# A change to a kernel

A Trainium2 kernel in raw Bass. Each change is traced through the code before it is run; then its result is given, and at the end why.

## The inputs

From the reference program:

~~~python
D_MODEL = 1024
BATCH = 1
SEQ = 2048
DEPTH = 2
BLOCK = 128
MLA_HEADS = 6
MLA_Q_RANK = 192
MLA_KV_RANK = 128
MLA_NOPE = 64
MLA_ROPE = 32
MLA_V = 64
DIFF_HEADS = 4
DIFF_QK = 32
DIFF_V = 64
SWA_HEADS = 6
SWA_KV_HEADS = 2
SWA_DIM = 64
WINDOW = 128
W_MLA = MLA_HEADS * MLA_V
W_DIFF = DIFF_HEADS * DIFF_V
W_SWA = SWA_HEADS * SWA_DIM
D_MIX = W_MLA + W_DIFF + W_SWA
IN_SIZES = (MLA_Q_RANK, MLA_KV_RANK, MLA_ROPE,
            DIFF_HEADS * 2 * DIFF_QK, DIFF_HEADS * 2 * DIFF_QK, W_DIFF,
            W_SWA, SWA_KV_HEADS * SWA_DIM, SWA_KV_HEADS * SWA_DIM,
            D_MIX)
D_IN = sum(IN_SIZES)
REL_BUCKETS = 32
REL_MAX_DIST = 128
BIAS_HEADS = DIFF_HEADS + SWA_HEADS
ROPE_THETA = 10000.0
DEEPNORM_ALPHA = (2 * DEPTH) ** 0.25
DEEPNORM_BETA = (8 * DEPTH) ** -0.25
kernel_name = "hymba_style_mla_diff_swa_encoder"
_drawn_inputs = setup_inputs
def setup_inputs(seed: int = 0) -> dict:
    key = jax.random.key(seed)
    ks = jax.random.split(key, 14)
    f32 = jnp.float32
    nrm = lambda k, shape, sc: jax.random.normal(k, shape, f32) * sc
    return {
        "x": nrm(ks[0], (BATCH, SEQ, D_MODEL), 1.0),
        "w_in": nrm(ks[1], (DEPTH, D_MODEL, D_IN), D_MODEL ** -0.5),
        "mla_q_norm": 1.0 + nrm(ks[2], (DEPTH, MLA_Q_RANK), 0.02),
        "mla_kv_norm": 1.0 + nrm(ks[3], (DEPTH, MLA_KV_RANK), 0.02),
        "mla_w_uq": nrm(ks[4], (DEPTH, MLA_Q_RANK, MLA_HEADS * (MLA_NOPE + MLA_ROPE)), MLA_Q_RANK ** -0.5),
        "mla_w_ukv": nrm(ks[5], (DEPTH, MLA_KV_RANK, MLA_HEADS * (MLA_NOPE + MLA_V)), MLA_KV_RANK ** -0.5),
        "diff_lambda": nrm(ks[6], (DEPTH, 4, DIFF_QK), 0.1),
        "diff_subln": 1.0 + nrm(ks[7], (DEPTH, DIFF_V), 0.02),
        "swa_sink": nrm(ks[8], (DEPTH, SWA_HEADS), 0.5),
        "rel_bias": nrm(ks[9], (REL_BUCKETS, BIAS_HEADS), 0.3),
        "w_out": nrm(ks[10], (DEPTH, D_MIX, D_MODEL), DEEPNORM_BETA * D_MIX ** -0.5),
        "ln_g": 1.0 + nrm(ks[11], (DEPTH, D_MODEL), 0.02),
        "ln_b": nrm(ks[12], (DEPTH, D_MODEL), 0.02),
    }
def setup_inputs(seed=0):
    import zlib
    import numpy as np
    out = dict(_drawn_inputs(seed))
    spreads = {}
    factors = {'mla_q_norm': 8.0,
     'mla_kv_norm': 8.0,
     'mla_w_uq': 3.834,
     'mla_w_ukv': 3.647,
     'diff_lambda': 8.0,
     'diff_subln': 8.0,
     'swa_sink': 64.0,
     'rel_bias': 4.791}
    for name, (base, spread) in spreads.items():
        noise = np.random.default_rng([zlib.crc32(name.encode()), seed]).standard_normal(out[name].shape)
        drawn = base * np.exp(spread * noise) if base else spread * noise
        out[name] = __import__('jax').numpy.asarray(drawn.astype(out[name].dtype))
    for name, factor in factors.items():
        out[name] = (out[name] * factor).astype(out[name].dtype)
    return out
~~~

## The kernel

This version passes the check below. Parts that the changes do not touch are left out, as marked.

~~~python
import math
from contextlib import ExitStack
import numpy as np
import concourse.bass as bass
from concourse import mybir
ALU = mybir.AluOpType
ACT = mybir.ActivationFunctionType
F32 = mybir.dt.float32
F32R = mybir.dt.float32r
AX = mybir.AxisListType
ds = bass.ds
DEPTH = 2
# ... lines 13 to 16 left out
NB = SEQ // P
CH = 512
NCH = SEQ // CH
MLA_HEADS, Q_RANK, KV_RANK, NOPE, ROPE, DV = 6, 192, 128, 64, 32, 64
DIFF_HEADS, DIFF_QK = 4, 32
SWA_HEADS, SWA_KV, SWA_DIM, WINDOW = 6, 2, 64, 128
# ... lines 23 to 39 left out
O_ROWS, SUMS = 4, 4
# ... lines 41 to 64 left out
        psum = top.enter_context(nc.psum_tensor("psum", [P, 8, 512], F32))
# ... lines 66 to 83 left out
def stage(shared, name):
    nc = shared[0]
    ctx = ExitStack()
    used = []
    def sem(n):
        used.append(nc.alloc_semaphore(f"{name}_{n}"))
        return used[-1]
    def clear():
        nc.clear_and_free_semaphores(used)
        nc.all_engine_barrier()
    ctx.callback(clear)
    sb = lambda n, shape, dt=F32: ctx.enter_context(nc.sbuf_tensor(f"{name}_{n}", shape, dt))
    two = lambda n: [sem(f"{n}{b}") for b in range(2)]
    return ctx, sb, sem, two
def carried(shared, layer, ahead):
    nc = shared[0]
    sb = lambda n, shape, dt=F32: ahead.enter_context(nc.sbuf_tensor(f"carry{layer}_{n}", shape, dt))
# ... lines 101 to 110 left out
    carry = {
# ... lines 112 to 120 left out
        "rot_a": pair[:, 0, :], "rot_b": pair[:, 1, :], "o_out": pair,
# ... lines 122 to 137 left out
    def clear():
        nc.clear_and_free_semaphores(list(sems.values()))
        nc.all_engine_barrier()
# ... lines 141 to 147 left out
def load_latent_stack(sp, h, q_a, k_a, q_b, k_b, q_rest, loaded, mq_d, mk_d, kr_d):
    K = NOPE + ROPE
# ... lines 150 to 160 left out
def input_projection(shared, layer, carry, c_ident, x, w_in, w_lat, w_val, q_norm, kv_norm, w_uq, w_uk, w_uv, c_rope, c_rope_tok,
                     raw_d, split_d, mq_d, mk_d, kr_d, v_d):
    nc, top, ident, ident_r, ones, psum = shared
# ... lines 164 to 167 left out
    KR, KS = slice(Q_RANK, Q_RANK + ROPE), slice(Q_RANK + ROPE, 2 * P)
    CKV = slice(2 * P, 3 * P)
# ... lines 170 to 220 left out
    with ctx:
# ... lines 222 to 244 left out
        GROUPS = [(wl_hi, wl_lo, w_lat, 0, 0), (wl_hi, wl_lo, w_lat, 1, 1), (wv_hi, wv_lo, w_val, 0, 2),
# ... lines 246 to 274 left out
        def use_bank(u, rows=slice(0, P)):
# ... lines 276 to 292 left out
        with nc.Block() as block:
            @block.sync
            def _(sp):
# ... lines 296 to 311 left out
                def load_group(n):
                    hi, lo, src, part, piece = GROUPS[n]
                    sp.dma_start(pieces[piece], src[layer, :, PIECE * part:PIECE * (part + 1)]
                                 ).then_inc(piece_loaded[piece], 16)
                def store_latent(c, part):
                    at = slice(c * CH, (c + 1) * CH)
# ... lines 318 to 344 left out
                def store_tile(g):
                    t = g % N_TILES
                    at = slice(g // N_TILES * HALF, (g // N_TILES + 1) * HALF)
# ... lines 348 to 352 left out
                    rows = slice((t - N_RAW) * P, (t - N_RAW + 1) * P)
# ... lines 354 to 376 left out
                for hf in range(2):
# ... lines 378 to 393 left out
                    for t in range(N_TILES):
# ... lines 395 to 401 left out
                        elif g + WSLOTS + 1 < 2 * N_TILES:
# ... lines 403 to 421 left out
            def _(pool):
# ... lines 423 to 430 left out
                def turn(c, n):
                    rows = slice(0, P) if n == 0 else slice(0, 2 * ROPE)
# ... lines 433 to 444 left out
                for hf in range(2):
                    for b in range(hf * HB, (hf + 1) * HB):
# ... lines 447 to 453 left out
                        elif b % HB in (5, 6):
# ... lines 455 to 468 left out
            def _(pe):
# ... lines 470 to 508 left out
                def tile(g):
# ... lines 510 to 517 left out
                    elif t >= 2:
# ... lines 519 to 531 left out
                def sweep(n):
# ... lines 533 to 537 left out
                    elif n >= 2:
# ... lines 539 to 547 left out
                for hf in range(2):
                    for b in range(hf * HB, (hf + 1) * HB):
                        at = slice(b % HB * P, (b % HB + 1) * P)
# ... lines 551 to 598 left out
            def _(act):
                def x_high(b):
                    at = slice(b % HB * P, (b % HB + 1) * P)
# ... lines 602 to 605 left out
                def latent(c, part):
                    def high(kind, n):
                        s = slot_of["lat", c, kind, n]
                        act.wait_ge(out_stored[s], stored_before["lat", c, kind, n])
                        rows = slice(0, P)
                        if kind == "turn":
                            act.wait_ge(rot_sum, 2 * c + n + 1)
                            if n == 1:
                                rows = slice(0, 2 * ROPE)
# ... lines 615 to 641 left out
                def group(n):
                    hi, lo, src, part, piece = GROUPS[n]
                    act.wait_ge(piece_loaded[piece], 16 if n < 3 else 32)
                    nc.scalar.activation(hi[:, 4 * part:4 * part + 4, :].rearrange("p k n -> p (k n)"), pieces[piece],
# ... lines 646 to 649 left out
                for hf in range(2):
                    for b in range(hf * HB, (hf + 1) * HB):
# ... lines 652 to 683 left out
                        at = slice(b % 4 * P, (b % 4 + 1) * P)
# ... lines 685 to 709 left out
            def _(dve):
                def x_low(b):
                    at = slice(b % HB * P, (b % HB + 1) * P)
# ... lines 713 to 715 left out
                def latent(c):
# ... lines 717 to 727 left out
                    nc.vector.tensor_tensor(rot_a[:, :], use_bank(u), rope[:, 0, :], ALU.mult).then_inc(rot_cut, 1)
                    dve.wait_ge(use_psum, u + 2)
                    nc.vector.tensor_tensor(rot_b[:, :], use_bank(u + 1), rope[:, 1, :], ALU.mult).then_inc(rot_cut, 1)
# ... lines 731 to 735 left out
                    first, second = slice(0, 2 * ROPE), slice(2 * ROPE, P)
                    nc.vector.tensor_tensor(rot_a[first, :], use_bank(u, first), rope[first, 0, :], ALU.mult
                                            ).then_inc(rot_cut, 1)
                    nc.vector.tensor_tensor(rot_b[first, :], use_bank(u, second), rope[second, 1, :], ALU.mult
                                            ).then_inc(rot_cut, 1)
                def group(n):
                    hi, lo, src, part, piece = GROUPS[n]
                    flat = lambda w: w[:, 4 * part:4 * part + 4, :].rearrange("p k n -> p (k n)")
                    dve.wait_ge(group_hi, n + 1)
                    nc.vector.tensor_tensor(flat(lo), pieces[piece], flat(hi), ALU.subtract).then_inc(group_lo, 1)
# ... lines 746 to 757 left out
                for hf in range(2):
                    for b in range(hf * HB, (hf + 1) * HB):
# ... lines 760 to 770 left out
                        nc.vector.tensor_tensor(c_tok[:, e, KR], psum[:, LAT, KR], rope_tok[:, 0, b, :], ALU.mult
                                                ).then_inc(key_cut, 1)
                        nc.vector.tensor_tensor(c_tok[:, e, KS], psum[:, LAT, KS], rope_tok[:, 1, b, :], ALU.mult
# ... lines 774 to 779 left out
                        nc.vector.tensor_scalar(c_tok[:, e, 0:Q_RANK], psum[:, LAT, 0:Q_RANK], inv[:, b, 0:1], None,
                                                ALU.mult)
                        nc.vector.tensor_scalar(c_tok[:, e, CKV], psum[:, LAT, CKV], inv[:, b, 1:2], None, ALU.mult
# ... lines 783 to 785 left out
                        if b == 2:
                            for n, (hi, lo, raw, gain, src) in enumerate(UPS):
                                dve.wait_ge(u_hi, n + 1)
                                nc.vector.scalar_tensor_tensor(lo, raw, gain, hi, ALU.mult, ALU.subtract).then_inc(u_lo, 1)
# ... lines 790 to 793 left out
                        at = slice(b % 4 * P, (b % 4 + 1) * P)
# ... lines 795 to 821 left out
def load_diff_head(sp, h, q_op, k_op, v_op, band, loaded, v_loaded, split_d, v_d, band_d, side_d, block_d):
    inc = lambda dst, src: sp.dma_start(dst.bitcast(F32), src).then_inc(loaded, 16)
    for m in range(2):
        row = h * (2 * DIFF_QK) + m * DIFF_QK
        key_row = row + (T_DK - T_DQ) * P
        for r, (pq, pk) in enumerate(((0, 0), (1, 0), (0, 1))):
            at = slice(r * DIFF_QK, (r + 1) * DIFF_QK)
# ... lines 829 to 835 left out
def latent_attention(shared, layer, tables, carry, lam_vecs, split_d, band_d, side_d, block_d,
                     mq_d, mk_d, kr_d, v_d, o_d):
    nc, top, ident, ident_r, ones, psum = shared
    ctx, sb, sem, two = stage(shared, f"mla{layer}")
    K, H = NOPE + ROPE, MLA_HEADS
    HALF = SEQ // 2
    UNITS, STEPS = 2 * H, 2 * H * NB
    QB = HALF // P
    LEAD, LAG, RING = 4, 2, 6
    S0, A0, PV, AUX = 0, 4, 6, 7
    Z_AT, M_AT, T_AT = 5, NB - LEAD + 1, 8
    DRAIN = Z_AT + 1
    LAST = UNITS - 1
    carry, carry_sems = carry
    o_out, q_rest, k_rest, row_max, neg_max, m_rows = (
        carry[n] for n in ("o_out", "q_rest", "k_rest", "row_max", "neg_max", "m_rows"))
    o_stored = [carry_sems[f"o_stored{b}"] for b in range(2)]
    swept, maxed, negated, m_turned, m_copied = (
        carry_sems[n] for n in ("swept", "maxed", "negated", "m_turned", "m_copied"))
    with ctx:
# ... lines 856 to 859 left out
        o_raw = sb("o_raw", [P, 2, CH])
        v_loaded = two("v_loaded")
        a_loaded, s_loaded, m_loaded = ([carry_sems[n], sem(f"{n}1")] for n in ("a_loaded", "s_loaded", "m_loaded"))
        scored, exped, pool_added, pv_done, pv_copied, z_psum, o_ready = (
            sem(n) for n in ("scored", "exped", "pool_added", "pv_done", "pv_copied", "z_psum", "o_ready"))
        inverted, dve_added = sem("inverted"), sem("dve_added")
# ... lines 866 to 894 left out
        with nc.Block() as block:
            @block.sync
            def _(sp):
# ... lines 898 to 900 left out
                def load(h):
                    b = h % 2
                    load_latent_leads(sp, h, q_a[b], k_a[b], a_loaded[b], mq_d, mk_d, kr_d)
                    load_latent_stack(sp, h, q_a[b], k_a[b], q_b[b], k_b[b], q_rest, s_loaded[b], mq_d, mk_d, kr_d)
                    load_v(h)
                def store(u):
                    h, c = u // 2, u % 2
                    sp.wait_ge(o_ready, u + 1)
                    dst = o_d[h * DV:(h + 1) * DV, c * HALF:(c + 1) * HALF].rearrange("d (a n) -> a d n", n=CH)
                    for a in range(2):
                        sp.dma_start(dst[a], o_out[a * DV:(a + 1) * DV, u % 2, :]).then_inc(o_stored[u % 2], 16)
                load_v(0)
                if tables:
                    for dst, src in ((onehot[:, :], c_onehot), (table[:, :], rel_bias), (scales[:, :], c_scales),
# ... lines 915 to 920 left out
                load(1)
                if tables:
# ... lines 923 to 927 left out
                                     ).then_inc(skewed, 16)
                    sp.wait_ge(skewed, 16 * BIAS_HEADS)
                    for h in range(BIAS_HEADS):
                        row = skew_d[h, P - 1:P - 1 + P * (REL_W - 1)].rearrange("(p n) -> p n", p=P)
                        sp.dma_start(tiles[:, h, :], row[:, 0:3 * P]).then_inc(toeplitz, 16)
                for u in range(UNITS):
                    store(u)
                    if tables and u == 4:
                        sp.wait_ge(masked, SWA_HEADS)
                        sp.dma_start(band_f_d.rearrange("h p n -> p h n"), tiles[:, DIFF_HEADS:BIAS_HEADS, :]
                                     ).then_inc(t_stored, 16)
                        sp.wait_ge(tiles_hi_ready, 1)
# ... lines 940 to 944 left out
                    if u == LAST - 3:
                        if tables:
                            sp.wait_ge(t_stored, 16 * 3)
                            for b in range(2):
                                sp.wait_ge(side_stored[b], 16 * (DIFF_HEADS + 1))
                        load_diff_head(sp, 0, carry["q_op"], carry["k_op"], carry["v_op"], carry["band"],
                                       carry_sems["loaded"], carry_sems["v_loaded"], split_d, v_d, band_d, side_d, block_d)
                        sp.dma_start(carry["vecs"][:, :, :], lam_vecs[layer:layer + 1].rearrange("o a n -> o (a n)")
                                     .partition_broadcast(P)).then_inc(carry_sems["lam_loaded"], 16)
                    if u % 2 == 1 and u // 2 + 2 < H:
                        sp.wait_ge(pv_done, (u + 1) * NB)
                        load(u // 2 + 2)
            @block.tensor
            def _(pe):
                def sweep(g):
                    u, qb, n = g // SWEEPS, g % SWEEPS // NCH, g % NCH
                    h, c = u // 2, u % 2
                    b = h % 2
# ... lines 963 to 965 left out
                    at = slice(c * HALF + qb * P, c * HALF + (qb + 1) * P)
                    nc.tensor.matmul(psum[:, sweep_bank(g), :], q_a[b][0:K, at], k_a[b][0:K, n * CH:(n + 1) * CH],
                                     start=True, stop=True).then_inc(swept, 1)
                def turn_max(u):
                    pe.wait_ge(negated, u + 1)
                    if u >= 2:
                        pe.wait_ge(inverted, u - 1)
                    nc.tensor.transpose(psum[0:QB, AUX, 0:P], neg_max[:, u % 2, :], ident[:, :]).then_inc(m_turned, 1)
                def scores(s):
                    u, kb = s // NB, s % NB
                    h, c = u // 2, u % 2
                    b = h % 2
                    if kb == 0 and c == 0:
# ... lines 979 to 981 left out
                    keys = slice(kb * P, (kb + 1) * P)
                    for m, (k_, q_) in enumerate(((k_a, q_a), (k_b, q_b))):
                        for a in range(2):
                            at = slice(c * HALF + a * CH, c * HALF + (a + 1) * CH)
# ... lines 986 to 989 left out
                def rest(s):
                    u, kb = s // NB, s % NB
                    h, c = u // 2, u % 2
                    if kb == 0:
# ... lines 994 to 997 left out
                    for a in range(2):
                        rows = slice(a * NOPE, a * NOPE + ROPE + 1)
                        last = nc.tensor.matmul(psum[:, S0 + 2 * (s % 2) + a, :], k_rest[rows, kb * P:(kb + 1) * P],
                                                q_rest[rows, h % 2, c, :], start=False, stop=True)
                    last.then_inc(scored, 1)
                def product(s):
                    u, kb = s // NB, s % NB
                    b = u // 2 % 2
                    if kb == 0:
                        pe.wait_ge(v_loaded[b], 16 * (u // 4 + 1))
                        if u >= 1:
                            pe.wait_ge(pv_copied, u)
                    pe.wait_ge(exped, s + 1)
                    for a in range(2):
                        last = nc.tensor.matmul(psum[a * DV:(a + 1) * DV, PV, :], v_op[:, b, kb, :],
                                                probs[:, s % RING, a * CH:(a + 1) * CH],
                                                start=(kb == 0), stop=(kb == NB - 1))
                    last.then_inc(pv_done, 1)
                def total(u):
                    pe.wait_ge(pool_added, (u + 1) * (NB - 1))
                    if u == LAST:
                        pe.wait_ge(dve_added, NB - 1)
                    if u >= 1:
                        pe.wait_ge(inverted, u)
                    if u + 1 < UNITS:
                        pe.wait_ge(m_copied, u + 2)
                    for a in range(2):
                        last = nc.tensor.matmul(psum[a * DV:(a + 1) * DV, AUX, :], ones[:, 0:DV],
                                                sum_pool[:, u % 2, a * CH:(a + 1) * CH], start=True, stop=True)
                    last.then_inc(z_psum, 1)
                for s in range(STEPS + DRAIN):
                    u, kb = s // NB, s % NB
                    if s < STEPS:
                        scores(s)
                        if tables and s == T_AT:
                            pe.wait_ge(t_loaded, 16 * 9)
                            pe.wait_ge(m_copied, 1)
                            nc.tensor.matmul(psum[0:BIAS_HEADS, AUX, 0:REL_W], table[:, :], onehot[:, :], start=True,
                                             stop=True).then_inc(rel_psum, 1)
                        if kb == M_AT and u + 1 < UNITS:
# ... lines 1038 to 1047 left out
                    if kb == Z_AT and u >= 1:
                        total(u - 1)
            @block.scalar
            def _(act):
                def shift(u):
                    act.wait_ge(m_turned, u + 1)
                    nc.scalar.activation(m_rows[:, u % 2, :], psum[0:QB, AUX, 0:P], ACT.Copy).then_inc(m_copied, 1)
# ... lines 1055 to 1057 left out
                        row = a * NOPE + ROPE
                        act.dma_start(q_rest[row:row + 1, h % 2, c, :].bitcast(F32),
                                      m_rows[a * QB // 2:(a + 1) * QB // 2, u % 2, :].bitcast(F32)
                                      ).then_inc(m_loaded[u % 2], 16)
                def raw_out(u):
                    act.wait_ge(pv_done, NB * (u + 1))
                    if u >= 2:
                        act.wait_ge(o_ready, u - 1)
                    nc.scalar.activation(o_raw[:, u % 2, :], psum[:, PV, :], ACT.Copy).then_inc(pv_copied, 1)
                for s in range(STEPS + LAG + 1):
                    u, kb = s // NB, s % NB
                    if kb == LAG and u >= 1:
                        raw_out(u - 1)
                    if s < STEPS:
                        act.wait_ge(scored, s + 1)
                        if s >= RING:
                            old = s - RING
                            act.wait_ge(pv_done, old + 1)
                            act.wait_ge(pool_added, added_with(old))
                            if old // NB == LAST:
# ... lines 1078 to 1081 left out
                    if kb == M_AT and u + 1 < UNITS:
                        shift(u + 1)
                    if tables and s == T_AT:
                        act.wait_ge(rel_psum, 1)
                        nc.scalar.activation(by_rel[:, :], psum[0:BIAS_HEADS, AUX, 0:REL_W], ACT.Copy, scale=scales[:, 0:1]
# ... lines 1087 to 1100 left out
            def _(pool):
                done = 0
                for u in range(UNITS):
                    mine = slice(0, CH if u == LAST else HALF)
                    acc = sum_pool[:, u % 2, mine]
                    if u >= 2:
                        pool.wait_ge(z_psum, u - 1)
                    for n, kb in enumerate(range(1, NB)):
                        s = u * NB + kb
# ... lines 1110 to 1126 left out
            def _(dve):
# ... lines 1128 to 1132 left out
                def negate(u):
                    dve.wait_ge(maxed, SWEEPS * (u + 1))
                    if u >= 2:
                        dve.wait_ge(m_turned, u - 1)
                    nc.vector.tensor_reduce(neg_max[:, u % 2, :], row_max[:, u % 2, :, :], AX.X, ALU.max, negate=True
                                            ).then_inc(negated, 1)
                def divide(u):
                    dve.wait_ge(z_psum, u + 1)
                    dve.wait_ge(pv_copied, u + 1)
                    if u >= 2:
                        dve.wait_ge(o_stored[u % 2], 32 * (u // 2))
                    nc.vector.reciprocal(o_out[:, u % 2, :], psum[:, AUX, :]).then_inc(inverted, 1)
                    dve.wait_ge(inverted, u + 1)
                    nc.vector.tensor_tensor(o_out[:, u % 2, :], o_raw[:, u % 2, :], o_out[:, u % 2, :], ALU.mult
                                            ).then_inc(o_ready, 1)
                def add_last(kb):
                    acc = sum_pool[:, LAST % 2, CH:HALF]
                    s = LAST * NB + kb
                    dve.wait_ge(exped, s + 1)
                    start = acc
                    if kb == 1:
                        dve.wait_ge(z_psum, LAST - 1)
                        start = probs[:, LAST * NB % RING, CH:HALF]
                    else:
                        dve.wait_ge(dve_added, kb - 1)
                    nc.vector.tensor_tensor(acc, start, probs[:, s % RING, CH:HALF], ALU.add).then_inc(dve_added, 1)
                for s in range(STEPS + DRAIN + 2):
                    u, kb = s // NB, s % NB
                    if s < STEPS and kb == M_AT and u + 1 < UNITS:
                        negate(u + 1)
                    if s + NB + LEAD < STEPS:
                        for g in range(2):
                            maximum(2 * (s + NB + LEAD) + g)
                    if tables and s == T_AT + 1:
                        dve.wait_ge(t_loaded, 16 * 9)
                        for h in range(DIFF_HEADS):
                            nc.vector.tensor_scalar(far_acc[:, h, :], sides[:, 0, :], far[:, 0, h:h + 1], None, ALU.mult
                                                    ).then_inc(chain, 1)
                            dve.wait_ge(chain, 2 * h + 1)
                            nc.vector.scalar_tensor_tensor(far_acc[:, h, :], sides[:, 1, :], far[:, 1, h:h + 1],
                                                           far_acc[:, h, :], ALU.mult, ALU.add).then_inc(chain, 1)
# ... lines 1174 to 1176 left out
                        nc.vector.tensor_scalar(far_acc[:, :, :], far_acc[:, :, :], rows[:, 0:1], None, ALU.mult
                                                ).then_inc(chain, 1)
                        dve.wait_ge(chain, 2 * DIFF_HEADS + 2)
                        nc.vector.scalar_tensor_tensor(side_b[:, :, :], far_hi[:, :, :], rows[:, 1:2], far_acc[:, :, :],
                                                       ALU.mult, ALU.add).then_inc(by_block, 1)
                    if tables and s == 2 * NB:
                        dve.wait_ge(toeplitz, 16 * BIAS_HEADS)
                        nc.vector.tensor_copy(tiles_hi[:, :, :], tiles[:, 0:DIFF_HEADS, :]).then_inc(tiles_hi_ready, 1)
                    if kb == Z_AT + 1 and u >= 1:
                        divide(u - 1)
                    if u == LAST and kb:
                        add_last(kb)
def diff_attention(shared, layer, carry, split_d, v_d, band_d, side_d, block_d, o_d, totals):
    nc, top, ident, ident_r, ones, psum = shared
    ctx, sb, sem, two = stage(shared, f"diff{layer}")
    H = DIFF_HEADS
    UNITS, GROUPS = H * NB, H * NB // 2
# ... lines 1194 to 1201 left out
    with ctx:
# ... lines 1203 to 1219 left out
        o_stored = two("o_stored")
        lam_chain, dots_ready, dots_exp = (sem(n) for n in ("lam_chain", "dots_ready", "dots_exp"))
        scored, maxed, shifted, exped, summed, inverted, ratio_ready = (
            sem(n) for n in ("scored", "maxed", "shifted", "exped", "summed", "inverted", "ratio_ready"))
        act_scaled, times_ratio, mixed, turn_done, copied, pv_done, odd_out, o_ready = (
            sem(n) for n in ("act_scaled", "times_ratio", "mixed", "turn_done", "copied", "pv_done", "odd_out", "o_ready"))
# ... lines 1226 to 1228 left out
        with nc.Block() as block:
            @block.sync
            def _(sp):
                def load(h):
                    b = h % 2
                    load_diff_head(sp, h, q_op[b], k_op[b], v_op[b], band[b], loaded[b], v_loaded[b], split_d, v_d,
                                   band_d, side_d, block_d)
                def store(h):
                    b, row = h % 2, (MLA_HEADS + h) * DV
                    sp.wait_ge(o_ready, (h + 1) * (NB // 2))
                    sp.dma_start(o_d[row:row + DV, :], o_head[:, b, :]).then_inc(o_stored[b], 16)
                load(1)
                for h in range(H):
                    store(h)
                    if h + 2 < H:
                        load(h + 2)
                    if h == H - 2:
                        for part in range(2):
                            rows = slice((T_SK - T_DQ) * P, (T_SK - T_DQ) * P + SWA_KV * SWA_DIM)
# ... lines 1248 to 1255 left out
                            rows = slice((T_SQ - T_DQ) * P, (T_SQ - T_DQ) * P + SWA_HEADS * SWA_DIM)
# ... lines 1257 to 1259 left out
                for b in range(2):
                    sp.wait_ge(carry_sems[f"o_stored{b}"], 16 * 2 * MLA_HEADS)
                    sp.wait_ge(o_stored[b], 16 * H // 2)
# ... lines 1263 to 1267 left out
            def _(pe):
                def scores(n, m, half):
                    h, qb = n // NB, n % NB
                    b, at = h % 2, slice(qb * P, (qb + 1) * P)
# ... lines 1272 to 1290 left out
                def turns(n, c):
                    if not 0 <= n < UNITS:
# ... lines 1293 to 1296 left out
                    for k in range(4):
                        kb = 4 * c + k
                        last = nc.tensor.transpose(psum[:, TURN, k * P:(k + 1) * P],
                                                   probs[:, n % DEEP, kb * P:(kb + 1) * P], ident[:, :])
                    last.then_inc(turn_done, 1)
                def products(n, place):
# ... lines 1303 to 1306 left out
                    if chunk == 0 and g >= 1:
                        pe.wait_ge(o_ready, g)
                    pe.wait_ge(copied, 4 * (2 * g + 1) + chunk + 1)
                    for kb in range(4 * chunk, 4 * chunk + 4):
                        e = kb % 2
                        last = nc.tensor.matmul(psum[e * DV:(e + 1) * DV, PV, 0:2 * P], v_op[b][:, kb, :],
                                                turned[:, g % 2, kb, :], start=(kb < 2), stop=(kb >= NB - 2))
                    if chunk == 3:
                        last.then_inc(pv_done, 1)
                for n in range(UNITS + DRAIN + 2):
                    on = n < UNITS
# ... lines 1318 to 1335 left out
            def _(act):
# ... lines 1337 to 1353 left out
                def copy(n, c):
                    if not 0 <= n < UNITS:
                        return
                    act.wait_ge(turn_done, 4 * n + c + 1)
                    if n >= 4:
                        act.wait_ge(pv_done, n // 2 - 1)
                    dst, src = copy_args(n, c)
                    nc.scalar.activation(dst, src, ACT.Copy).then_inc(copied, 1)
                def odd_half(g):
                    if not 0 <= g < GROUPS:
                        return
                    act.wait_ge(pv_done, g + 1)
                    if g >= 2:
                        act.wait_ge(o_ready, g - 1)
# ... lines 1368 to 1370 left out
                for n in range(UNITS + DRAIN + 2):
                    on = n < UNITS
# ... lines 1373 to 1376 left out
                    if 1 <= n <= UNITS:
# ... lines 1378 to 1383 left out
            def _(pool):
                for n in range(UNITS):
                    pool.wait_ge(ratio_ready, n + 1)
                    second, third = probs1[:, n % DEEP1, CH:HALF], probs1[:, n % DEEP1, HALF:SEQ]
                    nc.gpsimd.tensor_tensor(second, second, ratio[:, n % 2:n % 2 + 1].broadcast_to([P, HALF - CH]),
                                            ALU.mult).then_inc(times_ratio, 1)
# ... lines 1390 to 1393 left out
                    nc.gpsimd.tensor_tensor(third, third, ratio[:, n % 2:n % 2 + 1].broadcast_to([P, HALF]), ALU.mult
# ... lines 1395 to 1398 left out
                pool.wait_ge(o_ready, (H - 1) * (NB // 2))
                pool.wait_ge(mixed, 2 * UNITS)
                nc.gpsimd.memset(carry["keys_lo"][SWA_DIM:P].bitcast(F32), 0.0).then_inc(carry_sems["zeroed"], 1)
            @block.vector
            def _(dve):
# ... lines 1404 to 1407 left out
                def to_shift(n, m):
# ... lines 1409 to 1411 left out
                    nc.vector.tensor_scalar(shift[:, n % 2, m:m + 1], row_max[:, n % 2, m, 0:1],
                                            row_max[:, n % 2, m, 1:2], -DIFF_SCALE, ALU.max, ALU.mult
                                            ).then_inc(shifted, 1)
                def ratios(n):
                    if not 0 <= n < UNITS:
# ... lines 1417 to 1422 left out
                    nc.vector.reciprocal(inv1[:, n % 2:n % 2 + 1], totals[:, 1, qb, h:h + 1]).then_inc(inverted, 1)
                    dve.wait_ge(inverted, n + 1)
                    if n >= 2:
                        dve.wait_ge(times_ratio, 2 * (n - 1))
                    nc.vector.tensor_scalar(ratio[:, n % 2:n % 2 + 1], inv1[:, n % 2:n % 2 + 1],
                                            totals[:, 0, qb, h:h + 1], dots[:, 0:1], ALU.mult, ALU.mult
                                            ).then_inc(ratio_ready, 1)
                def copy(n, c):
                    if not 0 <= n < UNITS:
                        return
                    dve.wait_ge(turn_done, 4 * n + c + 1)
                    if n >= 4:
                        dve.wait_ge(pv_done, n // 2 - 1)
                    dst, src = copy_args(n, c)
                    nc.vector.tensor_copy(dst, src).then_inc(copied, 1)
                def output(g):
# ... lines 1439 to 1442 left out
                    if at == 0 and h >= 2:
                        dve.wait_ge(o_stored[h % 2], 16 * (h // 2))
                    nc.vector.tensor_tensor(o_head[:, h % 2, at:at + 2 * P], psum[0:DV, PV, 0:2 * P],
                                            odd[:, g % 2, :], ALU.add).then_inc(o_ready, 1)
                dve.wait_ge(lam_loaded, 16)
                for a in range(2):
                    nc.vector.tensor_tensor(prod[:, a, :], vecs[:, 2 * a, :], vecs[:, 2 * a + 1, :], ALU.mult
# ... lines 1450 to 1458 left out
                for n in range(UNITS + DRAIN + 2):
                    on = n < UNITS
# ... lines 1461 to 1473 left out
def early_output(shared, layer, carry, ahead):
# ... lines 1475 to 1487 left out
    names = ["w_loaded", "g_loaded", "o_loaded", "consts"] + [f"o_stored{b}" for b in range(O_ROWS)]
    sems = {n: nc.alloc_semaphore(f"early{layer}_{n}") for n in names}
    def clear():
        nc.clear_and_free_semaphores(list(sems.values()))
        nc.all_engine_barrier()
    ahead.callback(clear)
    return early, carry[1] | sems
def window_attention(shared, layer, early, sink, split_d, v_d, band_f_d, raw_d, w_out, subln, c_pairs, o_d):
    nc, top, ident, ident_r, ones, psum = shared
# ... lines 1497 to 1500 left out
    H = SWA_HEADS
    DEEP, ROWS = 3, O_ROWS
# ... lines 1503 to 1508 left out
    o_stored = [shared_sems[f"o_stored{b}"] for b in range(ROWS)]
    with ctx:
        v_op = sb("v_op", [P, SWA_KV, NB, DV])
        band = sb("band", [P, H, 3 * P])
        sinks = sb("sinks", [P, H])
        neg_sinks = sb("neg_sinks", [P, H])
        probs = sb("probs", [P, DEEP, H, 3 * P])
        turned = sb("turned", [P, 2, SWA_KV, 3, GRP * P])
        neg_top = sb("neg_top", [P, 2, H])
        row_sum = sb("row_sum", [P, 2, H])
        sink_gap = sb("sink_gap", [P, 2, H])
        sink_exp = sb("sink_exp", [P, 2, H])
        denom = sb("denom", [P, 2, H])
        inv = sb("inv", [P, 2, H])
# ... lines 1523 to 1526 left out
        denoms, inverted, scaled, turn_done, pv_done, o_ready = (
            sem(n) for n in ("denoms", "inverted", "scaled", "turn_done", "pv_done", "o_ready"))
# ... lines 1529 to 1544 left out
        with nc.Block() as block:
            @block.sync
            def _(sp):
                sp.dma_start(sinks[:, :], sink[layer:layer + 1, :].partition_broadcast(P)).then_inc(consts, 16)
                for a in range(0, H, GRP):
                    sp.dma_start(band[:, a:a + GRP, :], band_f_d[a:a + GRP].rearrange("h p n -> p h n")).then_inc(consts, 16)
                for c in range(NCH):
                    at = slice(c * CH, (c + 1) * CH)
                    blocks = slice(c * CH // P, (c + 1) * CH // P)
# ... lines 1554 to 1556 left out
                    if c:
                        for part in range(2):
                            src = split_d[part, SQ0:SQ0 + H * SWA_DIM, at].rearrange("(h d) n -> d h n", d=SWA_DIM)
# ... lines 1560 to 1567 left out
                for qb in range(NB):
                    sp.wait_ge(o_ready, qb + 1)
                    at = slice(qb * P, (qb + 1) * P)
                    for g in range(SWA_KV):
                        row = O0 + g * GRP * DV
                        sp.dma_start(o_d[row:row + GRP * DV, at].rearrange("(h d) n -> d h n", d=DV),
                                     o_rows[g * DV:(g + 1) * DV, qb % ROWS]).then_inc(o_stored[qb % ROWS], 16)
                    if qb == 3:
                        for b in range(2):
                            sp.wait_ge(o_stored[b], 16 * SWA_KV)
                        sp.dma_start(o_in[:, :, :], o_d[:, 0:CO].rearrange("(k p) n -> p k n", p=P)).then_inc(o_loaded, 16)
            @block.gpsimd
            def _(pool):
                for qb in range(NB):
                    pool.wait_ge(inverted, qb + 1)
                    for h in range(H):
# ... lines 1584 to 1588 left out
            def _(pe):
# ... lines 1590 to 1601 left out
                def turns(qb, i):
                    n, g, k = batches(qb)[i]
                    if k == 0:
                        pe.wait_ge(scaled, H * qb + (g + 1) * GRP)
# ... lines 1606 to 1611 left out
                def pv(qb):
                    a, z = window(qb)
                    if qb >= 1:
                        pe.wait_ge(o_ready, qb)
# ... lines 1616 to 1623 left out
                    last.then_inc(pv_done, 1)
# ... lines 1625 to 1644 left out
            def _(act):
# ... lines 1646 to 1656 left out
                def copy(qb, i):
                    n, dst, src = copy_args(qb, i)
                    if i == 0 and qb >= 2:
                        act.wait_ge(pv_done, qb - 1)
                    act.wait_ge(turn_done, n + 1)
                    nc.scalar.activation(dst, src, ACT.Copy).then_inc(copied[0], 1)
                def cast(n):
                    if n == 0:
                        act.wait_ge(scored, H * NB)
# ... lines 1666 to 1672 left out
                for n in range(NB + 2):
                    if n == NB:
                        act.wait_ge(o_loaded, 16)
                        act.wait_ge(exped, H * NB)
# ... lines 1677 to 1691 left out
            def _(dve):
# ... lines 1693 to 1699 left out
                def gaps(qb):
                    dve.wait_ge(topped, H * (qb + 1))
                    nc.vector.tensor_tensor(sink_gap[:, qb % 2, :], sinks[:, :], neg_top[:, qb % 2, :], ALU.add
                                            ).then_inc(gapped, 1)
                def inverses(qb):
                    e = qb % 2
                    dve.wait_ge(exped, H * (qb + 1))
# ... lines 1707 to 1710 left out
                    nc.vector.reciprocal(inv[:, e, :], denom[:, e, :]).then_inc(inverted, 1)
                    dve.wait_ge(inverted, qb + 1)
                def copy(qb, i):
                    n, dst, src = copy_args(qb, i)
                    if i == 1 and qb >= 2:
                        dve.wait_ge(pv_done, qb - 1)
                    dve.wait_ge(turn_done, n + 1)
                    nc.vector.tensor_copy(dst, src).then_inc(copied[1], 1)
                def output(qb):
                    dve.wait_ge(pv_done, qb + 1)
                    if qb >= ROWS:
                        dve.wait_ge(o_stored[qb % ROWS], 16 * SWA_KV * (qb // ROWS))
                    nc.vector.tensor_copy(o_rows[:, qb % ROWS], psum[:, PV, 0:GRP * P].rearrange(
                        "p (h n) -> p h n", n=P)).then_inc(o_ready, 1)
                dve.wait_ge(consts, 48)
                nc.vector.tensor_scalar(neg_sinks[:, :], sinks[:, :], -1.0, None, ALU.mult).then_inc(negated, 1)
# ... lines 1727 to 1731 left out
                def gate_part(n):
# ... lines 1733 to 1736 left out
                    nc.vector.tensor_tensor(o_in[:, a:z], o_in[:, a:z], gate[:, a:z], ALU.mult).then_inc(part_gated, 1)
# ... lines 1738 to 1758 left out
def output_projection(shared, layer, early, x, raw_d, o_d, totals, ln_g, ln_b, dst):
    nc, top, ident, ident_r, ones, psum = shared
# ... lines 1761 to 1769 left out
    o_stored = [shared_sems[f"o_stored{b}"] for b in range(O_ROWS)]
    with ctx:
# ... lines 1772 to 1796 left out
        with nc.Block() as block:
            @block.sync
            def _(sp):
# ... lines 1800 to 1811 left out
                for b in range(O_ROWS):
                    sp.wait_ge(o_stored[b], 16 * SWA_KV * NB // O_ROWS)
# ... lines 1814 to 1906 left out
            def _(pool):
# ... lines 1908 to 1917 left out
                for n in range(NB):
# ... lines 1919 to 1925 left out
                    nc.gpsimd.tensor_tensor(res[:, e, :], res[:, e, :], g_row[:, :], ALU.mult).then_inc(scaled, 1)
# ... lines 1927 to 1929 left out
            def _(dve):
                def mean_squares(c):
# ... lines 1932 to 1935 left out
                    nc.vector.scalar_tensor_tensor(mean_sq[:, c % 2, :], psum[:, MS if c else SUMS, 0:NR], 1.0 / DV,
                                                   eps_sq[:, c * TB:(c + 1) * TB, :].rearrange("p t h -> p (t h)"),
                                                   ALU.mult, ALU.add).then_inc(mean_ready, 1)
# ... lines 1939 to 1967 left out
                def moments_of(n):
# ... lines 1969 to 1974 left out
                    nc.vector.scalar_tensor_tensor(res[:, e, :], x_in[:, e, :], ALPHA,
                                                   psum[:, b:b + 2, :].rearrange("p a n -> p (a n)"),
                                                   ALU.mult, ALU.add).then_inc(summed, 1)
# ... lines 1978 to 1985 left out
                def centre(n):
                    e = n % 2
                    dve.wait_ge(rstd_ready, n + 1)
                    nc.vector.tensor_scalar(res[:, e, :], res[:, e, :], moments[:, e, 0:1], rstd[:, e:e + 1],
                                            ALU.subtract, ALU.mult).then_inc(centred, 1)
# ... lines 1991 to 2024 left out
def constants():
# ... lines 2026 to 2033 left out
    kb, qb = np.arange(NB)[:, None], np.arange(NB)[None, :]
# ... lines 2035 to 2097 left out
~~~

## The check

Each version is built for the chip and then run in the instruction-level simulator with its race detector on. The run must end, and the outputs must be finite and agree with the reference within bounds. A version can fail by a data race, a semaphore race, a deadlock, NaN or inf, wrong values, a read of memory that it has not written, or a refusal by the build. The simulator fills memory that was never written with NaN and refuses most reads of bytes that still belong to an earlier tile.

## Change 1, to the kernel above

~~~diff
--- before.py
+++ after.py
@@ -90,7 +90,6 @@
         return used[-1]
     def clear():
         nc.clear_and_free_semaphores(used)
-        nc.all_engine_barrier()
     ctx.callback(clear)
     sb = lambda n, shape, dt=F32: ctx.enter_context(nc.sbuf_tensor(f"{name}_{n}", shape, dt))
     two = lambda n: [sem(f"{n}{b}") for b in range(2)]
~~~

### Trace

1. The diff has one hunk, in `clear()` inside `stage()`. It removes `nc.all_engine_barrier()` after `nc.clear_and_free_semaphores(used)`. It touches every semaphore made through `sem(...)` or `two(...)` of a stage. No shape, bank, index or tile changes. The `clear()` functions of `carried` and `early_output` keep their barrier.

2. When does this `clear()` run? `ctx.callback(clear)` is registered before any `ctx.enter_context(nc.sbuf_tensor(...))`, and an ExitStack unwinds last in, first out. So at the end of `with ctx:` the `nc.Block()` has already closed, the SBUF tensors are released next, and `clear()` emits the clears last. After that, the old text made all five engines meet. In the new text the instruction streams go straight into whatever the next stage emits.

3. What does the next stage do with the ids? `clear_and_free_semaphores` returns them to the allocator, and `stage(shared, f"mla{layer}")` allocates anew: `v_loaded`, `a_loaded` and its siblings' second entries, `scored`, `exped`, `pool_added`, `pv_done` and so on. Chip ids number 256, and freeing exists so that later stages take the same ids. Which id meets which name is not printed.

4. Trace of the boundary from `input_projection` to `latent_attention`. Suppose the clear is issued on one engine E. Every other engine finishes its old block and goes to the `mla` block. SP's first printed load there is `load_v(0)`, preceded by left-out lines 898 to 900; its body is not printed, but its target is `v_loaded[0]`, and PE later waits `16 * (u // 4 + 1)`, 16 for u = 0. If E is not SP, nothing printed orders this DMA's +16 after E's clear. A late clear would wipe the 16, and PE's `pe.wait_ge(v_loaded[b], 16 ...)` would then never be met.

5. Could E being SP save it? Then SP's increments follow its own clear, but ACT runs `act.wait_ge(scored, s + 1)` with s = 0, a wait for 1. If `scored` has an id on which the previous stage counted above 1, the wait passes on the leftover count before the clear lands. DVE's `dve.wait_ge(z_psum, u + 1)` and Pool's `pool.wait_ge` have the same form. So for any choice of E, other engines' waits or increments on reused ids are unordered with the clear. The Trainium skill states that engines have their own instruction streams and synchronize only through semaphores, so program text order between two engines gives nothing.

6. Does the closing of the old block do the job? Any meeting at the end of `nc.Block()` comes before the clear, since the block is inside `with ctx:`. It orders old waits before the clear. It does not order the clear before new increments, which is the job of the removed line.

7. Does some other barrier stand between? The `clear()` in `carried` and that in `early_output` end in `nc.all_engine_barrier()`, but they belong to `ahead`. `carry_sems` are still used in `latent_attention` (`swept`, `maxed`, `o_stored0`) and in `diff_attention` (`sp.wait_ge(carry_sems[f"o_stored{b}"], 16 * 2 * MLA_HEADS)`), and `early_output` passes `carry[1] | sems` on to the window and output stages. So the carry semaphores cannot have been cleared between `input_projection` and `latent_attention`, nor between `latent_attention` and `diff_attention`. These two boundaries have no carried barrier. The driver that calls the stages is left out; whether the start of a Block synchronizes the engines is not shown either.

8. Do carried semaphores order it by chance? At the mla start, PE and DVE may wait on `swept` and `maxed` counts from the earlier stage, but those were incremented before the clear, so they carry no edge from it. SP's `load_v(0)` has no printed wait on E.

9. Data hazards: buffers of the old stage are reused by the next one. Whatever completion the old block's end gave still holds, since the removed line followed it. A data race could follow from a wait passed on a leftover count, but only as a consequence of the semaphore fault.

10. Weighing: the clear of a stage's semaphores is unordered with the next stage's increments and waits on the same ids, at several boundaries in each of two layers. The detector should report this on every schedule. A lost increment with a hang, or a data race through a stale wait, depends on timing and ranks below. What could avert it is an unseen meeting at block entry or inside the clear. The forecast is a semaphore race.

Verdict before the run: it fails with a semaphore race (chance of passing: 9 in 100).

### Result

The version failed with a semaphore race.

~~~text
SemaphoreRace: SP (I-4695) increments semaphore 118:mla0_v_loaded0 from 0 to 16 but is not ordered after Pool (I-4691), which cleared it: on hardware the increment may land before that and be discarded.
~~~

## Why change 1 failed

Another version passed the same check. Against the failing version (the hunks that bear on the fault; 10 others are left out):

~~~diff
--- before.py
+++ after.py
@@ -90,6 +90,7 @@
         return used[-1]
     def clear():
         nc.clear_and_free_semaphores(used)
+        nc.all_engine_barrier()
     ctx.callback(clear)
     sb = lambda n, shape, dt=F32: ctx.enter_context(nc.sbuf_tensor(f"{name}_{n}", shape, dt))
     two = lambda n: [sem(f"{n}{b}") for b in range(2)]
~~~

At the end of a stage, `ctx.callback(clear)` runs `nc.clear_and_free_semaphores(used)`. With `nc.all_engine_barrier()` removed, nothing printed after it holds the other engines. The message shows that the clear sits on Pool (I-4691), and that SP's I-4695 raises `118:mla0_v_loaded0` from 0 to 16. That 16 is one DMA increment, which fits the `load_v(0)` that SP issues early in its `latent_attention` block; its body is not printed, so the exact line is likely rather than shown. Number 118 is presumably an id freed by the preceding stage and allocated again.

In the simulated order the clear came first, since the message says that Pool "cleared it" and the count starts at 0, but no edge puts SP's increment after it. If the clear landed later, it would wipe the 16, and PE's `pe.wait_ge(v_loaded[b], 16 * (u // 4 + 1))` would not be met.

The deciding rule is in the message: an increment must be ordered after the clear. The Trainium skill's architecture page supports it: engines run their own streams and synchronize only through semaphores. A chip is therefore exposed too; not run there.

Hunk 1 puts the barrier back after the clear. That is a real cure, because every engine then passes it before using reused ids.

The trace in hindsight. The forecast was right, for the right cause. Step 4 decided it: SP's first load in the mla block, +16 on `v_loaded[0]`, unordered with a clear on another engine, exactly the semaphore the message names.

Unproven, though not shown false, in step 10: "The detector should report this on every schedule"; only one run is shown.

The result settles which engine clears (Pool), so step 5's case of SP clearing does not arise. It also settles that neither a Block's start nor the unseen driver orders this increment after the clear, the doubt left open in steps 7 and 10. Step 3's reuse of ids and step 4's unprinted `load_v` body were inferences; the message fits both.

To carry over. When a change removes a barrier that follows a semaphore clear-and-free, find the next increments on other engines that can take the freed ids, and ask what orders them after the clear.
